# A change to a kernel

A Trainium2 kernel in Tile for eight cores. Each change is traced through the code before it is run; then its result is given, and at the end why.

## The inputs

From the reference program:

~~~python
D_MODEL = 1024
BATCH = 1
SEQ = 512
DEPTH = 2
CTX_LEN = 256
GRID_W = 64
EPS = 1e-6
D_CONV = 512
CONV_WIDTH = 31
GLA_HEADS = 4
GLA_DK = 64
GLA_DV = 128
GLA_QK = GLA_HEADS * GLA_DK
GLA_V = GLA_HEADS * GLA_DV
GLA_RANK = 16
GLA_GATE_NORM = 16.0
GLA_CHUNK = 64
ATT_HEADS = 8
ATT_KV_HEADS = 2
ATT_GROUP = ATT_HEADS // ATT_KV_HEADS
ATT_HD = 64
ATT_Q = ATT_HEADS * ATT_HD
ATT_KV = ATT_KV_HEADS * ATT_HD
ATT_BLOCK = 128
ROPE_AXIS_DIM = ATT_HD // 2
ROPE_THETA = 10000.0
IN_SPLITS = (D_CONV, D_CONV, D_CONV,
             GLA_QK, GLA_QK, GLA_V, GLA_V, GLA_RANK, GLA_RANK,
             ATT_Q, ATT_KV, ATT_KV, ATT_Q,
             D_MODEL, D_MODEL, D_MODEL)
N_IN = sum(IN_SPLITS)
kernel_name = 'hybrid_flow_block'
_drawn_inputs = setup_float32
def setup_float32(seed: int = 0) -> dict:
    key = jax.random.key(0)
    ks = jax.random.split(key, 22)
    def nrm(k, shape, s):
        return jax.random.normal(k, shape, jnp.float32) * s
    return {
        'x': nrm(ks[0], (BATCH, SEQ, D_MODEL), 1.0),
        'c': nrm(ks[1], (BATCH, D_MODEL), 1.0),
        'ctx': nrm(ks[2], (BATCH, CTX_LEN, D_MODEL), 1.0),
        'c_ctx': nrm(ks[3], (D_MODEL,), 1.0),
        'norm_g': 1.0 + nrm(ks[4], (DEPTH, D_MODEL), 0.02),
        'w_mod': nrm(ks[5], (DEPTH, D_MODEL, 3 * D_MODEL), 0.5 * D_MODEL ** -0.5),
        'b_mod': nrm(ks[6], (DEPTH, 3 * D_MODEL), 0.01),
        'w_in': nrm(ks[7], (DEPTH, D_MODEL, N_IN), D_MODEL ** -0.5),
        'b_in': nrm(ks[8], (DEPTH, N_IN), 0.01),
        'conv_dw_w': nrm(ks[9], (DEPTH, CONV_WIDTH, D_CONV), CONV_WIDTH ** -0.5),
        'conv_dw_b': nrm(ks[10], (DEPTH, D_CONV), 0.01),
        'conv_ln_g': 1.0 + nrm(ks[11], (DEPTH, D_CONV), 0.02),
        'conv_ln_b': nrm(ks[12], (DEPTH, D_CONV), 0.01),
        'w_conv_out': nrm(ks[13], (DEPTH, D_CONV, D_MODEL), D_CONV ** -0.5),
        'gla_w_gate': nrm(ks[14], (DEPTH, 2, GLA_RANK, GLA_QK), GLA_RANK ** -0.5),
        'gla_b_gate': nrm(ks[15], (DEPTH, 2, GLA_QK), 0.1),
        'gla_norm_g': 1.0 + nrm(ks[16], (DEPTH, GLA_DV), 0.02),
        'w_gla_out': nrm(ks[17], (DEPTH, GLA_V, D_MODEL), GLA_V ** -0.5),
        'q_norm_g': 1.0 + nrm(ks[18], (DEPTH, ATT_HD), 0.02),
        'k_norm_g': 1.0 + nrm(ks[19], (DEPTH, ATT_HD), 0.02),
        'w_attn_out': nrm(ks[20], (DEPTH, ATT_Q, D_MODEL), ATT_Q ** -0.5),
        'w_out': nrm(ks[21], (DEPTH, D_MODEL, D_MODEL), D_MODEL ** -0.5),
    }
def setup_float32(seed=0):
    import zlib
    import numpy as np
    out = dict(_drawn_inputs(seed))
    spreads = {}
    factors = {'ctx': 2.929,
     'c_ctx': 3.007,
     'norm_g': 8.0,
     'b_mod': 6.623,
     'b_in': 8.0,
     'conv_dw_b': 8.0,
     'conv_ln_g': 8.0,
     'conv_ln_b': 8.0,
     'gla_b_gate': 8.0,
     'gla_norm_g': 8.0,
     'q_norm_g': 8.0,
     'k_norm_g': 8.0}
    for name, (base, spread) in spreads.items():
        noise = np.random.default_rng([zlib.crc32(name.encode()), seed]).standard_normal(out[name].shape)
        drawn = base * np.exp(spread * noise) if base else spread * noise
        out[name] = jnp.asarray(drawn.astype(out[name].dtype))
    for name, factor in factors.items():
        out[name] = (out[name] * factor).astype(out[name].dtype)
    return out
def setup_inputs():
    return {k: jnp.asarray(v).astype(jnp.bfloat16) for k, v in setup_float32(0).items()}
~~~

## The kernel

This version passes the check below. Parts that the changes do not touch are left out, as marked.

~~~python
import ml_dtypes
import numpy as np
import concourse.bass as bass
from concourse import mybir
BF = mybir.dt.bfloat16
FH = mybir.dt.float16
F32 = mybir.dt.float32
ACT = mybir.ActivationFunctionType
OP = mybir.AluOpType
AX = mybir.AxisListType
P = 128
NC_ = 8
D = 1024
KT = 8
TX = 512
TC = 256
T = TX + TC
EPS = 1e-6
GROUPS = [list(range(8))]
C_QK, C_V, C_CONV, C_GATE, C_AG, C_Q, C_K, C_M = 0, 128, 256, 384, 512, 640, 768, 896
NCOL = 1280
R_B = 32
R_QKG, R_GNG, R_LNG, R_LNB, R_DWB = 52, 54, 56, 64, 72
A8 = ("core_a", "core_b", "hbm")
A4 = ("core_a", "core_b")
def input_shard_spec():
    return {
        "w_mod": (None, None, A8),
        "b_mod": (None, A8),
        "conv_dw_w": (None, None, A8),
        "conv_dw_b": (None, A8),
        "gla_w_gate": (None, None, None, A4),
        "gla_b_gate": (None, None, A4),
    }
def _tables():
# ... lines 36 to 38 left out
    same = (j // 64) == (i // 64)
# ... lines 40 to 46 left out
    for m in range(P):
        if m % 32 < 16:
            rot[m + 16, m] = -1.0
        else:
            rot[m - 16, m] = 1.0
    t = np.arange(TX)
    fr = 10000.0 ** (-np.arange(16, dtype=np.float32) / 16.0)
    ang = np.zeros((P, TX), np.float32)
    for p in range(P):
        d = p % 64
        pos = (t // 64) if d < 32 else (t % 64)
        ang[p] = pos.astype(np.float32) * fr[d % 16]
    f1 = np.concatenate([rot, eye], axis=1).astype(np.float32)
    f2 = np.concatenate([np.cos(ang), np.sin(ang)], axis=1).astype(np.float32)
    return b, f1, f2
LNX = "natural_log_exp_and_others"
EXT = "exp_and_others"
def kernel(tc, ins, outs):
# ... lines 65 to 77 left out
    with es:
        cst = es.enter_context(tc.sbuf_pool(name="cst", bufs=1))
        wk = es.enter_context(tc.sbuf_pool(name="wk", bufs=1))
        ps = es.enter_context(tc.psum_pool(name="ps", bufs=1))
        pinned = [True]
        class Pin:
            def __init__(self, e):
                self.e = e
            def __getattr__(self, name):
                f = getattr(self.e, name)
                def g(*a, **k):
                    r = f(*a, **k)
                    return tc.keep_in_program_order(r) if pinned[0] else r
                return g
        V, S, G, TE = Pin(nc.vector), Pin(nc.scalar), Pin(nc.gpsimd), Pin(nc.tensor)
        def preload(name):
            tc.keep_in_program_order(S.preload_act_table_set(name))
        def big(name, dt=F32):
            return ps.tile([P, 1024], dt, name=name, tag="big", bufs=3)
        def sml(name, dt=F32):
            return ps.tile([P, 512 if dt == F32 else 1024], dt, name=name, tag="sml", bufs=2)
        eyeh = cst.tile([P, P], FH, name="eyeh")
        rowt1 = wk.tile([32, P], BF, name="rowt1", tag="rowt1")
# ... lines 101 to 103 left out
        tb = cst.tile([P, bt.shape[1]], BF, name="tb")
        S.dma_start(out=tb[:], in_=bt_d[:, :])
        mF, mB, nmF, nmB, blk, eye = [tb[:, 128 * i:128 * i + 128] for i in range(6)]
        id2 = tb[:, 768:832]
        S.copy(out=eyeh[:], in_=eye)
        wmod = [None, None]
        def load_wmod(l, tag):
            wm = wk.tile([P, KT, 384], BF, name="wm", tag=tag)
            nc.sync.dma_start(out=wm[:], in_=ins["w_mod"][l].rearrange("(k p) n -> p k n", p=P))
            wmod[l] = wm
        load_wmod(0, "gay")
        bmod = wk.tile([1, 2, 384], BF, name="bmod")
        S.dma_start(out=bmod[:], in_=ins["b_mod"][:, :].unsqueeze(0))
        tf1 = cst.tile([P, ft1.shape[1]], F32, name="tf1")
        S.dma_start(out=tf1[:], in_=f1_d[:, :])
        rot, eyef = tf1[:, 0:128], tf1[:, 128:256]
        xn = wk.tile([P, 6, D], BF, name="xn", tag="h")
        for q_ in range(2):
            nc.sync.dma_start(out=xn[:, 2 * q_:2 * q_ + 2, :], in_=x_in[256 * q_:256 * q_ + 256, :].rearrange("(n p) d -> p n d", p=P))
        nc.sync.dma_start(out=xn[:, 4:6, :], in_=ctx_in.rearrange("(n p) d -> p n d", p=P))
        src_w = [w_in[l].rearrange("(k p) n -> p k n", p=P) for l in range(2)]
        hh_, kv_ = sp // 2, sp // 4
        SEG_A = ((C_QK, sp * 64 + 3104, 64), (C_QK + 64, kv_ * 64 + 3616, 64), (C_AG, sp * 64 + 3872, 64), (C_AG + 64, None, 32))
        SEG_B = ((C_V, sp * 64 + 2048, 64), (C_V + 64, kv_ * 64 + 3744, 64),
# ... lines 128 to 130 left out
        def load_seg(wt, l, segs):
            for dst, off, w in segs:
                src = src_w[l][:, :, 3072:3104] if off is None else src_w[l][:, :, bass.ds(off, w)]
                nc.sync.dma_start(out=wt[:, :, dst:dst + w], in_=src)
        def hold(ap, src):
            nc.gpsimd.tensor_copy(out=ap, in_=src)
        wt0 = cst.tile([P, KT, NCOL], BF, name="win0", tag="win")
        wins = [wt0]
        tf2 = cst.tile([P, ft2.shape[1]], F32, name="tf2")
        cosT, sinT = tf2[:, 0:512], tf2[:, 512:1024]
        rowa = wk.tile([16, P], BF, name="rowa")
        rowb = wk.tile([P, P], BF, name="rowb")
        G.memset(rowa[:], 0.0)
        G.memset(rowb[:], 0.0)
        wu = cst.tile([33, 2, P], BF, name="wu")
        G.memset(wu[:], 0.0)
        def brow(t_, r, c0, base, step, n, off, w=64):
            if n == 1:
                return G.dma_start(out=t_[r:r + 2, c0:c0 + w], in_=b_in[:, bass.ds(off + base, w)])
            return G.dma_start(out=t_[r:r + 2 * n, c0:c0 + w],
                        in_=b_in[:, base:base + step * n].rearrange("l (s c) -> s l c", s=n)[:, :, bass.ds(off, w)])
        def load_rows_a():
            h, kv = gp // 2, gp // 4
            brow(rowa, 0, 0, 3104, 0, 1, gp * 64)
            brow(rowa, 0, 64, 3616, 128, 2, kv * 64)
            brow(rowa, 4, 0, 3872, 0, 1, gp * 64)
            G.dma_start(out=rowa[4:6, 64:96], in_=b_in[:, 3072:3104])
            for d_ in range(2):
                G.dma_start(out=wu[16 * d_:16 * d_ + 16, :, 64 * d_:64 * d_ + 64], in_=ins["gla_w_gate"][:, d_].rearrange("l r c -> r l c"))
            G.dma_start(out=wu[32:33, :, :].rearrange("o l (d c) -> o l d c", d=2), in_=ins["gla_b_gate"][:, :, :].unsqueeze(0))
            brow(rowa, 2, 0, 2048, 0, 1, gp * 64)
        def load_rows_b():
            h = gp // 2
            (brow(rowb, R_B + 4, 0, 1536, 256, 2, h * 64))
            (G.dma_start(out=rowb[R_QKG:R_QKG + 2, 0:64], in_=ins["q_norm_g"][:, :]))
            (G.dma_start(out=rowb[R_QKG:R_QKG + 2, 64:128], in_=ins["k_norm_g"][:, :]))
            (G.dma_start(out=rowb[R_B + 8:R_B + 14, :],
                        in_=b_in[:, 4384:7456].rearrange("l (s c) -> s l c", s=3)[:, :, bass.ds(gp * 128, 128)]))
            (brow(rowb, R_B, 0, 0, 1024, 2, gp * 64))
            (brow(rowb, R_B, 64, 512, 2048, 2, gp * 64))
            (G.dma_start(out=rowb[0:31, :].rearrange("m (l c) -> m l c", l=2), in_=ins["conv_dw_w"][:, :, :].rearrange("l m c -> m l c")))
            (G.dma_start(out=rowb[R_DWB:R_DWB + 2, 0:64], in_=ins["conv_dw_b"][:, :]))
            (G.dma_start(out=rowb[R_GNG:R_GNG + 2, :], in_=ins["gla_norm_g"][:, :]))
            (G.dma_start(out=rowb[R_LNG:R_LNG + 8, :], in_=ins["conv_ln_g"].rearrange("l (k p) -> (l k) p", p=P)))
            (G.dma_start(out=rowb[R_LNB:R_LNB + 8, :], in_=ins["conv_ln_b"].rearrange("l (k p) -> (l k) p", p=P)))
        epsc = cst.tile([P, 4], F32, name="epsc")
# ... lines 177 to 181 left out
        hl = cst.tile([1, 4], BF, name="hl")
# ... lines 183 to 185 left out
        preload(LNX)
        t1 = sml("t1", BF)
        TE.transpose(t1[:, 0:32], rowt1[:, :], eye[0:32, 0:32])
        colA = cst.tile([P, 32], F32, name="colA")
        V.tensor_copy(out=colA[:], in_=t1[:, 0:32])
        cth = wk.tile([P, 16], F32, name="cth")
        V.tensor_scalar(out=cth[:], in0=colA[:, 0:16], scalar1=-80.0, scalar2=None, op0=OP.max)
        S.activation(cth[:], cth[:], ACT.Exp, scale=-1.0)
        V.tensor_scalar(out=cth[:], in0=cth[:], scalar1=1.0, scalar2=None, op0=OP.add)
        V.reciprocal(cth[:], cth[:])
        V.tensor_tensor(out=cth[:], in0=cth[:], in1=colA[:, 0:16], op=OP.mult)
        cs = cst.tile([P, KT, 4], FH, name="cs")
        V.tensor_copy(out=cs[:, :, 0:2], in_=cth[:].rearrange("p (j k) -> p k j", j=2))
        V.tensor_tensor(out=cs[:, :, 2:4], in0=cth[:].rearrange("p (j k) -> p k j", j=2), in1=cs[:, :, 0:2], op=OP.subtract)
        mevs = [None, None]
        def mod_k(l, pm, k):
            w = wmod[l][:, k, :] if l == 0 else wmod[l][k // 4][:, k % 4, :]
            TE.matmul(pm[0:4, 0:384], cs[:, k, :], w, start=(k == 0), stop=False)
            if k == KT - 1:
                TE.matmul(pm[0:4, 0:384], hl[:], bmod[:, l, :], start=False, stop=True)
        def mod_mine(l, pm):
            mine = wk.tile([4, 2, 384], FH, name="mmine", tag=f"mmine{l}")
            V.tensor_copy(out=mine[:, 0, :], in_=pm[0:4, 0:384])
            V.tensor_tensor(out=mine[:, 1, :], in0=pm[0:4, 0:384], in1=mine[:, 0, :], op=OP.subtract)
            return mine
        def mod_send(l, every, mine):
            with tc.collective(replica_groups=GROUPS, shared_outs=every, sems=2) as cc:
                incs = [cc.remote_dma_broadcast_einops(every[a_], mine[:, a_, :], remote_sem=cc.sems[a_], repeat="R p f -> S p R f") for a_ in range(2)]
                for a_ in range(2):
                    cc.wait_inc(cc.sems[a_], incs[a_], acquire=[every[a_]])
            mevs[l] = every
        def mod_cols(l, g0, g1, name):
            ev = mevs[l]
            pc = sml("pc")
            for g in range(g0, g1):
                for a_ in range(2):
                    TE.matmul(pc[:, 2 * g:2 * g + 2], ev[a_][:, g // 3, (g % 3) * P:(g % 3) * P + P], sel16[:], start=(a_ == 0), stop=(a_ == 1))
            m = cst.tile([P, g1 - g0, 2], F32, name=f"{name}{l}")
            V.tensor_copy(out=m[:].rearrange("p a b -> p (a b)"), in_=pc[:, 2 * g0:2 * g1])
            return m
        def mod_scale(l, m):
            A = cst.tile([P, KT, 2], F32, name=f"modA{l}")
            V.tensor_scalar(out=A[:], in0=m[:, 8:16, :], scalar1=1.0, scalar2=None, op0=OP.add)
            V.tensor_tensor(out=A[:], in0=A[:], in1=colA[:, 16 + 8 * l:24 + 8 * l].unsqueeze(2).to_broadcast([P, KT, 2]), op=OP.mult)
            return A
        def mod_recv(l):
            m = mod_cols(l, 0, 16, "mod")
            return m, mod_scale(l, m)
        def mod_gate_row():
            ev = mevs[1]
            gb = cst.tile([64, D], FH, name="gateb")
            pg = big("pg")
            for c0, c1, r, f in ((0, 256, 5, 128), (256, 512, 6, 0), (512, 640, 6, 256), (640, 1024, 7, 0)):
                for a_ in range(2):
                    TE.matmul(pg[0:64, c0:c1], selx[:], ev[a_][:, r, f:f + c1 - c0], start=(a_ == 0), stop=(a_ == 1))
            S.activation(gb[:], pg[0:64, :], ACT.Copy, scale=0.5)
            return gb
        sel16 = cst.tile([4, 2], FH, name="sel16")
        G.tensor_tensor(out=sel16[:], in0=eye[0:4, 0:2], in1=eye[0:4, 2:4], op=OP.add)
        selx = cst.tile([4, 64], FH, name="selx")
        G.tensor_copy(out=selx[:], in_=sel16[:, 0:1].to_broadcast([4, 64]))
        ss = wk.tile([P, 6], F32, name="ss")
        sqa = wk.tile([P, D], F32, name="sqa", tag="pe")
        sqv = wk.tile([P, D], F32, name="sqv", tag="pay")
        def sumsq(n):
            if n % 2:
                S.activation(sqa[:], xn[:, n, :], ACT.Square, accum_out=ss[:, n:n + 1])
            else:
                V.scalar_tensor_tensor(out=sqv[:], in0=xn[:, n, :], scalar=1.0, in1=xn[:, n, :], op0=OP.mult, op1=OP.mult, accum_out=ss[:, n:n + 1])
        sumsq(0)
        sumsq(1)
        pm0 = sml("pm")
        for k in range(KT):
            mod_k(0, pm0, k)
        mine0 = mod_mine(0, pm0)
        mod_send(0, [wk.tile([4, NC_, 384], FH, name=f"mevery{a_}", tag=f"he{a_}")[:] for a_ in range(2)], mine0)
# ... lines 262 to 266 left out
        for a_ in range(2):
            wm_ = wk.tile([P, 4, 384], BF, name="wm1", tag=("A1", "A2")[a_])
# ... lines 269 to 271 left out
        nc.sync.dma_start(out=tf2[:], in_=f2_d[:, :])
        load_seg(wt0, 0, SEG_B[6:])
        load_rows_b()
        for n in range(2, 6):
            sumsq(n)
        xT = wk.tile([P, KT, T], BF, name="xT", tag="xT")
        def xpose(src, idn, k, dt):
            tp = big("tp", dt) if k % 2 == 0 else sml("tp", dt)
            for n in range(6):
                TE.transpose(tp[:, n * P:(n + 1) * P], src[:, n, k * P:(k + 1) * P], idn)
            return tp
        def xT_k(k):
            tp = xpose(xn, eye, k, BF)
            (V.tensor_copy if k % 2 else S.copy)(out=xT[:, k, :], in_=tp[:, 0:T])
        xT_k(0)
        xT_k(1)
        lnr = wk.tile([P, 6], F32, name="lnr")
        S.activation(lnr[:], ss[:], ACT.Ln, bias=eps_c, scale=1.0 / D)
        rr = wk.tile([P, 6], F32, name="rr")
        S.activation(rr[:], lnr[:], ACT.Exp, scale=-0.5)
        xT_k(2)
        xr = wk.tile([P, 6, D], FH, name="xr", tag="xr")
        for n in range(6):
            V.tensor_scalar(out=xr[:, n, :], in0=xn[:, n, :], scalar1=rr[:, n:n + 1], scalar2=None, op0=OP.mult)
        xT_k(4)
        m_all = mod_cols(0, 0, 24, "mod")
        m0, g0 = m_all[:, 0:16, :], m_all[:, 16:24, :]
        A0 = mod_scale(0, m0)
        xT_k(3)
        xT_k(6)
        xT_k(5)
        xT_k(7)
        h = wk.tile([P, KT, T], FH, name="h", tag="h")
        whi = wk.tile([P, 2, KT, P], FH, name="whi", tag="pay")
        wlo = wk.tile([P, 2, KT, P], FH, name="wlo", tag="pe")
        wt = wins[0]
        pm1 = big("pm")
        for k in range(KT):
            tp = xpose(xr, eyeh[:], k, FH)
            mod_k(1, pm1, k)
            for (c0, c1, j) in ((0, TX, 0), (TX, T, 1)):
                if k % 2:
                    V.tensor_scalar(out=h[:, k, c0:c1], in0=tp[:, c0:c1], scalar1=A0[:, k, j:j + 1], scalar2=m0[:, k, j:j + 1], op0=OP.mult, op1=OP.add)
                else:
                    S.activation(h[:, k, c0:c1], tp[:, c0:c1], ACT.Identity, scale=A0[:, k, j:j + 1], bias=m0[:, k, j:j + 1])
        mine1 = mod_mine(1, pm1)
        rh = wk.tile([P, 2, 6], FH, name="rh")
        V.tensor_copy(out=rh[:, 0, :], in_=rr[:])
        V.tensor_tensor(out=rh[:, 1, :], in0=rr[:], in1=rh[:, 0, :], op=OP.subtract)
        t2 = sml("t2", BF)
        TE.transpose(t2[:, 0:16], rowa[:, :], eye[0:16, 0:16])
        cola = cst.tile([P, 16], F32, name="cola")
        V.tensor_copy(out=cola[:], in_=t2[:, 0:16])
        w32s = [wk.tile([P, KT, P], F32, name="w32", tag=("gay", "he0")[j]) for j in range(2)]
        for j in range(2):
            V.tensor_tensor(out=w32s[j][:], in0=wt[:, :, C_QK:C_QK + P], in1=A0[:, :, j:j + 1].to_broadcast([P, KT, P]), op=OP.mult)
            S.copy(out=whi[:, j], in_=w32s[j][:])
        shl = wk.tile([P, KT, 4], FH, name="shl")
        V.tensor_copy(out=shl[:, :, 0:2], in_=m0[:, 0:8, :])
        V.tensor_tensor(out=shl[:, :, 2:4], in0=m0[:, 0:8, :], in1=shl[:, :, 0:2], op=OP.subtract)
        ones16 = cst.tile([P, P], FH, name="ones16")
        onesb = cst.tile([P, P], BF, name="onesb")
        o512 = cst.tile([P, P], FH, name="o512")
        o512b = cst.tile([P, P], BF, name="o512b")
        o128b = cst.tile([P, P], BF, name="o128b")
        lrt = cst.tile([33, T], FH, name="lrt")
# ... lines 338 to 340 left out
        for a_ in range(2):
            dg = wk.tile([P, 6, P], FH, name="dg", tag=("A7", "A3")[a_])
            G.tensor_tensor(out=dg[:], in0=eyeh[:].unsqueeze(1).to_broadcast([P, 6, P]), in1=rh[:, a_, :].unsqueeze(2).to_broadcast([P, 6, P]), op=OP.mult)
            dgs.append(dg)
        vblk = cst.tile([P, 6, 2, 64], BF, name="vblk")
        G.memset(vblk[:], 0.0)
        av = cst.tile([P, 6, P], FH, name="av")
        G.memset(av[:, :, 64:128], 1.0)
        kA = cst.tile([65, T], FH, name="kA")
        G.memset(kA[64:65, :], 1.0)
        U = cst.tile([P, 544 + 288], FH, name="U")
        G.memset(U[:], 0.0)
        m65 = cst.tile([P, 6, 65], FH, name="m65")
        G.memset(m65[:], 0.0)
        sb = cst.tile([P, 12, 64], BF, name="sb")
        G.memset(sb[:], 0.0)
        taps = cst.tile([P, 2, 16], F32, name="taps")
# ... lines 358 to 360 left out
        col = cst.tile([P, P], F32, name="col")
        colh = cst.tile([P, P], F32, name="colh")
        dgws = [cst.tile([P, 16, 64], BF, name=f"dgw{l}") for l in range(2)]
        xres = [cst.tile([P, 4, 96], F32, name=f"xres{b}") for b in range(2)]
        def columns():
            t3 = sml("t3", BF)
            TE.transpose(t3[:, 0:P], rowb[:, :], eye)
            V.tensor_copy(out=col[:], in_=t3[:, 0:P])
            V.tensor_scalar(out=colh[:], in0=col[:], scalar1=0.5, scalar2=None, op0=OP.mult)
            V.tensor_copy(out=col[64:128, R_B + 4:R_B + 8], in_=col[0:64, R_B + 4:R_B + 8])
            for l in range(2):
                lo = 64 * l
                V.tensor_copy(out=taps[0:64, l, :], in_=col[lo:lo + 64, 0:31:2])
                V.tensor_copy(out=taps[64:128, l, 0:15], in_=col[lo:lo + 64, 1:30:2])
        def late_consts():
            for l in range(2):
                G.tensor_tensor(out=dgws[l][:], in0=id2.unsqueeze(1).to_broadcast([P, 16, 64]),
                                in1=taps[:, l, :].unsqueeze(2).to_broadcast([P, 16, 64]), op=OP.mult)
            for b in range(2):
                G.tensor_copy(out=xres[b][:, :, 0:64], in_=xT[:, 4 * b:4 * b + 4, bass.ds(gp * 64, 64)])
                G.tensor_copy(out=xres[b][:, :, 64:96], in_=xT[:, 4 * b:4 * b + 4, bass.ds(gp * 32 + TX, 32)])
        def load_wout(l, after=None):
            r = {}
            for nme in ("w_attn_out", "w_gla_out", "w_conv_out"):
                t_ = cst.tile([P, 4, D], BF, name=nme, tag=nme)
# ... lines 386 to 389 left out
            t_ = cst.tile([P, KT, D], BF, name="w_out", tag="w_out")
            if after is not None:
                hold(t_[0:4, 0, 0:1], after)
            nc.sync.dma_start(out=t_[:], in_=ins["w_out"][l].rearrange("(k p) n -> p k n", p=P))
            r["w_out"] = t_
            return r
        wouts = load_wout(0, A0[0:4, 0, 0:1])
        gateb_ = [None]
        xnat_ = []
        def layer(l, hsrc, xres, wo, gate2):
            last = l == 1
            wt = wins[l]
            nt = 64 if last else 96
            TQ = TX if last else T
            nq = TQ // P
            def hs(k, ctx):
                if l == 0:
                    return hsrc[:, k, TX:T] if ctx else hsrc[:, k, 0:TX]
                he_ = hsrc[k // 4]
                return he_[:, :, k % 4, 64:96] if ctx else he_[:, :, k % 4, 0:64]
            def bcol(g, lo=0, hi=P):
                return col[lo:hi, R_B + 2 * g + l:R_B + 2 * g + l + 1]
            def bcolh(g, lo=0, hi=P):
                return colh[lo:hi, R_B + 2 * g + l:R_B + 2 * g + l + 1]
            def acol(g, lo=0, hi=P):
                return cola[lo:hi, 2 * g + l:2 * g + l + 1]
            def proj(c0, n, full, name, alloc=big):
                pt = alloc(name)
                projk(pt, c0, n, full, range(KT))
                return pt
            def projk(pt, c0, n, full, ks):
                for k in ks:
                    w = wt[:, k, c0:c0 + n]
                    TE.matmul(pt[0:n, 0:TX], w, hs(k, 0), start=(k == 0), stop=(k == KT - 1))
                    if full:
                        TE.matmul(pt[0:n, TX:T], w, hs(k, 1), start=(k == 0), stop=(k == KT - 1))
            def v8(ap):
                return ap.rearrange("p (s t) -> p s t", s=NC_)
            def emit2(fn, j, dst):
                fn(dst[:, :, j, 0:64], 0, TX)
                if not last:
                    fn(dst[:, :, j, 64:96], TX, T)
            def exchange(d3, s3):
                with tc.collective(replica_groups=GROUPS, shared_outs=[d3], sems=1) as cc:
                    (recv,) = cc.sems
                    inc = cc.remote_dma_broadcast_einops(d3, s3, remote_sem=recv, rearrange="R p S f -> S p R f")
                    cc.wait_inc(recv, inc, acquire=[d3])
            PT_TAG = "xT"
# ... lines 438 to 449 left out
            qk = wk.tile([P, T], F32, name="qk", tag="A1")
            gqk = wk.tile([P, 1], F32, name="gqk")
            agx = wk.tile([64, T], FH, name="agx", tag="agx")
            vT = wk.tile([P, T], FH, name="vT", tag="aB")
            gv = wk.tile([P, 6, 64], FH, name="gv")
            def values():
                pv = proj(C_V, P, True, "pv")
                S.activation(vT[:], pv[:, 0:T], ACT.Identity, bias=acol(1))
            def values_t():
                pvt = sml("pvt", FH)
                for n in range(6):
                    TE.transpose(pvt[:, n * P:(n + 1) * P], vT[:, n * P:(n + 1) * P], eyeh[:])
                pvv = pvt[:, 0:T].rearrange("p (n c) -> p n c", c=P)
                V.tensor_copy(out=gv[:], in_=pvv[:, :, 0:64])
                V.tensor_copy(out=av[:, :, 0:64], in_=pvv[:, :, 64:128])
                G.tensor_copy(out=vblk[0:64, :, 0, :], in_=gv[0:64, :, :])
                G.tensor_copy(out=vblk[64:128, :, 1, :], in_=gv[64:128, :, :])
            l1 = wk.tile([P, 6, P], FH, name="l1", tag="A6")
            mn = wk.tile([P, 6, P], FH, name="mn", tag="A5")
            def zgate():
                pz = big("pz")
                for n in range(6):
                    TE.matmul(pz[:, n * P:(n + 1) * P], lrt[:, n * P:(n + 1) * P], wu[:, l, :], start=True, stop=True)
                la = wk.tile([P, T], F32, name="la", tag="A4")
                S.activation(la[:], pz[:, 0:T], ACT.Abs)
                S.activation(la[:], la[:], ACT.Exp, scale=-1.0)
                S.activation(l1[:].rearrange("p n c -> p (n c)"), la[:], ACT.Ln, bias=one_c)
                V.tensor_scalar(out=mn[:].rearrange("p n c -> p (n c)"), in0=pz[:, 0:T], scalar1=0.0, scalar2=None, op0=OP.min)
            V.tensor_scalar(out=agx[:, 0:TQ], in0=pa[0:64, 0:TQ], scalar1=acol(2, 0, 64), scalar2=0.5, op0=OP.add, op1=OP.mult)
            sq = wk.tile([P, T], FH, name="sq", tag="sq")
            if l == 0:
# ... lines 481 to 489 left out
                Rb = wk.tile([P, T], F32, name="Rb", tag="A8")
                S.copy(out=Rb[:], in_=prb[:, 0:T])
                bq0 = wk.tile([P, 2], F32, name="bq0")
                V.tensor_scalar(out=bq0[:], in0=pb[:, 0:2], scalar1=acol(0), scalar2=None, op0=OP.add)
                bq = wk.tile([P, 2], F32, name="bq")
# ... lines 495 to 519 left out
            rs = wk.tile([P, T], F32, name="rs", tag="A7")
# ... lines 521 to 529 left out
            qn = wk.tile([P, T], F32, name="qn", tag="A4")
            V.scalar_tensor_tensor(out=qn[:], in0=qk[:], scalar=gqk[:, 0:1], in1=rs[:], op0=OP.mult, op1=OP.mult)
            qc = wk.tile([P, TX], F32, name="qc", tag="A8")
            G.tensor_tensor(out=qc[:], in0=qn[:, 0:TX], in1=cosT, op=OP.mult)
            E2 = wk.tile([P, T], F32, name="E2", tag="A3")
            E1 = wk.tile([P, T], F32, name="E1", tag="A2")
            dec = wk.tile([P, 12], F32, name="dec")
# ... lines 537 to 540 left out
            decs = wk.tile([P, 12], F32, name="decs")
# ... lines 542 to 544 left out
            kin = wk.tile([P, T], BF, name="kin", tag="kin")
            V.scalar_tensor_tensor(out=kin[:], in0=pk[:, 0:T], scalar=bcol(3), in1=E2[:], op0=OP.add, op1=OP.mult)
            def half(name):
                return sml(name) if last else big(name)
            preload(EXT)
            pc = proj(C_CONV, P, not last, "pc", half)
            agt = wk.tile([64, T], FH, name="agt", tag="agt")
            sg = wk.tile([64, T], FH, name="sg", tag="A7")
# ... lines 553 to 566 left out
            qin = wk.tile([P, T], BF, name="qin", tag="qin")
            V.scalar_tensor_tensor(out=qin[:, 0:TQ], in0=pq[:, 0:TQ], scalar=bcol(2), in1=E1[:, 0:TQ], op0=OP.add, op1=OP.mult)
            rsn = wk.tile([P, TX], F32, name="rsn", tag="A6")
            V.tensor_tensor(out=rsn[:], in0=pr[:, 0:TX], in1=sinT, op=OP.mult)
            V.tensor_tensor(out=qn[:, 0:TX], in0=qc[:], in1=rsn[:], op=OP.add)
            qA = wk.tile([65, T], FH, name="qA", tag="qA")
            V.tensor_copy(out=qA[0:64, 0:TQ], in_=qn[0:64, 0:TQ])
            S.copy(out=kA[0:64, :], in_=qn[64:128, :])
            kT = wk.tile([P, 6, P], BF, name="kT", tag="kT")
            V.tensor_copy(out=kT[:].rearrange("p n c -> p (n c)"), in_=ptk[:, 0:T])
            pgt = proj(C_GATE, P, not last, "pgt", half)
            gth = wk.tile([P, T], FH, name="gth", tag="A7")
            S.activation(gth[:, 0:TQ], pgt[:, 0:TQ], ACT.Tanh, scale=0.5, bias=bcolh(1))
            if l == 0:
                q2 = wk.tile([P, T], FH, name="q2", tag="q2")
                k2 = wk.tile([P, T], FH, name="k2", tag="k2")
                kh = wk.tile([P, T], FH, name="kh", tag="aF")
# ... lines 584 to 588 left out
            gx = wk.tile([P, T], FH, name="gx", tag="A8")
# ... lines 590 to 597 left out
            y = wk.tile([P, 12, 64], F32, name="y", tag="A5")
            def chain(s):
                if s == 0:
                    V.tensor_copy(out=y[:, 1, :], in_=pcn[:, 0:64])
                else:
                    V.scalar_tensor_tensor(out=y[:, s + 1, :], in0=y[:, s, :], scalar=decs[:, s - 1:s], in1=pcn[:, s * 64:(s + 1) * 64], op0=OP.mult, op1=OP.add)
            gay = wk.tile([P, NC_, 5, nt], FH, name="gay", tag="gay")
            mx = wk.tile([P, 6], F32, name="mx")
            pns = {}
            def score_n(n):
                pn = big("pn")
                if n < 4:
                    TE.matmul(pn[:, 0:TX], qA[0:64, n * P:(n + 1) * P], kA[0:64, 0:TX], start=True, stop=True)
                TE.matmul(pn[:, TX:T], qA[0:64, n * P:(n + 1) * P], kA[0:64, TX:T], start=True, stop=True)
                pns[n] = pn
            def rowmax(n):
                V.tensor_reduce(out=mx[:, n:n + 1], in_=pns[n][:, (0 if n < 4 else TX):T], axis=AX.X, op=OP.max)
            def merge_gate(j):
                pm_ = proj(C_M + j * P, P, not last, "pm_", half)
                emit2(lambda o, a, b: S.activation(o, v8(pm_[:, a:b]), ACT.Tanh, scale=0.5, bias=bcolh(4 + j)), 1 + j, gay)
            score_n(0)
            for s in range(0, 3):
# ... lines 620 to 623 left out
            for s in range(3, 7):
                chain(s)
            emit2(lambda o, a, b: V.scalar_tensor_tensor(out=o, in0=v8(gth[:, a:b]), scalar=1.0, in1=v8(gx[:, a:b]), op0=OP.add, op1=OP.mult), 0, gay)
            for s in range(7, 11):
                chain(s)
# ... lines 629 to 636 left out
            merge_gate(2)
            if not last:
                score_n(4)
                score_n(5)
# ... lines 641 to 643 left out
            aF = wk.tile([P, 6, P], FH, name="aF", tag="aF")
            aB = wk.tile([P, 6, P], FH, name="aB", tag="aB")
            V.tensor_scalar(out=m65[:, 0:nq, 64:65], in0=mx[:, 0:nq].unsqueeze(2), scalar1=-1.0, scalar2=None, op0=OP.mult)
            for p0, mk, dst in ((0, mF, aF), (64, mB, aB)):
                pg = half("pg2")
                for n in range(nq):
                    TE.matmul(pg[:, n * P:(n + 1) * P], kin[p0:p0 + 64, n * P:(n + 1) * P], qin[p0:p0 + 64, n * P:(n + 1) * P], start=True, stop=True)
                V.tensor_tensor(out=dst[:, 0:nq, :], in0=pg[:, 0:TQ].rearrange("p (n c) -> p n c", c=P),
                                in1=mk.unsqueeze(1).to_broadcast([P, nq, P]), op=OP.mult)
            pmr = half("pmr")
            for n in range(nq):
                TE.matmul(pmr[0:65, n * P:(n + 1) * P], m65[:, n, :], eye, start=True, stop=True)
            V.tensor_copy(out=qA[64:65, 0:TQ], in_=pmr[64:65, 0:TQ])
            V.scalar_tensor_tensor(out=agx[:, 0:TQ], in0=agt[:, 0:TQ], scalar=1.0, in1=agx[:, 0:TQ], op0=OP.add, op1=OP.mult)
            preload(LNX)
            if l == 0:
                mev1 = wk.tile([4, 2, NC_, 384], FH, name="mev1", tag="h")
                mod_send(1, [mev1[:, a_] for a_ in range(2)], mine1)
            pcv = half("pcv")
            for off, c0, c1 in ((0, 0, TX), (544, TX, T)):
                if c0 >= TQ:
                    continue
                for mm in range(16):
                    TE.matmul(pcv[0:64, c0:c1], dgws[l][:, mm, :], U[:, off + 2 * mm:off + 2 * mm + c1 - c0], start=(mm == 0), stop=(mm == 15))
            emit2(lambda o, a, b: V.tensor_scalar(out=o[0:64], in0=v8(pcv[0:64, a:b]), scalar1=col[0:64, R_DWB + l:R_DWB + l + 1], scalar2=None, op0=OP.add), 4, gay)
            po = half("po")
            for n in range(nq):
                c = n * P
                TE.matmul(po[0:64, c:c + P], gv[:, n, :], aF[:, n, :], start=True, stop=False)
                TE.matmul(po[0:64, c:c + P], gv[:, n, :], aB[:, n, :], start=False, stop=False)
                for q_ in range(2):
                    TE.matmul(po[0:64, c + 64 * q_:c + 64 * q_ + 64], sb[:, 2 * n + q_, :], qin[:, c + 64 * q_:c + 64 * q_ + 64], start=False, stop=(q_ == 1))
            emit2(lambda o, a, b: S.activation(o[64:128], v8(po[0:64, a:b]), ACT.Copy, scale=1.0 / 16), 4, gay)
            ge = wk.tile([P, NC_, 5, nt], FH, name="ge", tag="xr")
            exchange(ge[:].rearrange("p r a t -> p r (a t)"), gay[:].rearrange("p s a t -> p s (a t)"))
            def pair(name, tags, dt=FH):
                return [wk.tile([P, 4, nt], dt, name=f"{name}{b}", tag=tags[b]) for b in range(2)]
            if not last:
                gatx = pair("gatx", ("A1", "A2"), F32)
                for b in range(2):
                    for c0, c1, j in ((0, 64, 0), (64, 96, 1)):
                        G.tensor_scalar(out=gatx[b][:, :, c0:c1], in0=gate2[:, 4 * b:4 * b + 4, j:j + 1].to_broadcast([P, 4, c1 - c0]), scalar1=0.5, scalar2=None, op0=OP.mult)
            PT = wk.tile([P, 6, T], FH, name="PT", tag="xT")
            pO = big("pO")
            kts = (4, 5, 0, 1, 2, 3)
            def pv_(i):
                kt = kts[i]
                if i < 2 and not last:
                    TE.matmul(pO[:, TX:T], av[:, kt, :], PT[:, kt, TX:T], start=(i == 0), stop=(i == 1))
                TE.matmul(pO[:, 0:TX], av[:, kt, :], PT[:, kt, 0:TX], start=(i == 0), stop=(i == 5))
            rc = wk.tile([64, T], F32, name="rc", tag="A5")
            rch = wk.tile([64, T], FH, name="rch", tag="A8")
            pay = wk.tile([64, NC_, nt], FH, name="pay", tag="pay")
            def recip(c0, c1):
                S.activation(rc[:, c0:c1], pO[64:128, c0:c1], ACT.Ln)
                S.activation(rch[:, c0:c1], rc[:, c0:c1], ACT.Exp, scale=-1.0)
            def payload(c0, c1, t0, t1):
                V.tensor_tensor(out=agx[:, c0:c1], in0=agx[:, c0:c1], in1=rch[:, c0:c1], op=OP.mult)
                V.tensor_tensor(out=pay[:, :, t0:t1], in0=v8(pO[0:64, c0:c1]), in1=v8(agx[:, c0:c1]), op=OP.mult)
            for i, kt in enumerate(kts):
                pS = big("pS") if (not last or kt % 2) else sml("pS1")
                nn = T if (kt >= 4 and not last) else TX
                for c0, c1 in ((0, TX), (TX, T)):
                    if c0 >= nn:
                        continue
                    TE.matmul(pS[:, c0:c1], kA[:, kt * P:(kt + 1) * P], qA[:, c0:c1], start=True, stop=(l == 1))
                    if l == 0:
                        TE.matmul(pS[:, c0:c1], k2[:, kt * P:(kt + 1) * P], q2[:, c0:c1], start=False, stop=True)
                S.activation(PT[:, kt, 0:nn], pS[:, 0:nn], ACT.Exp)
                if i >= 2:
                    pv_(i - 2)
                if i == 3 and not last:
                    recip(TX, T)
                    payload(TX, T, 64, 96)
# ... lines 718 to 720 left out
            oT = wk.tile([P, 4, nt], FH, name="oT", tag="aB")
            gG = wk.tile([P, 4, nt], FH, name="gG", tag="kT")
            gA = wk.tile([P, 4, nt], FH, name="gA", tag="kst")
            for r in range(2):
                V.tensor_copy(out=oT[64 * r:64 * r + 64], in_=ge[64:128, r::2, 4, :])
            osq = wk.tile([P, 4, nt], BF, name="osq", tag="kh")
            S.activation(osq[:], oT[:], ACT.Square)
            recip(0, TX)
            for r in range(2):
                V.tensor_scalar(out=gG[64 * r:64 * r + 64], in0=ge[64:128, r::2, 0, :], scalar1=col[64 * r:64 * r + 64, R_GNG + l:R_GNG + l + 1], scalar2=None, op0=OP.mult)
                V.tensor_copy(out=gA[64 * r:64 * r + 64], in_=ge[0:64, r::2, 0, :])
            pmu = sml("pmu")
            for R in range(8):
                TE.matmul(pmu[:, 0:nt], o512[0:64, :], ge[0:64, R, 4, :], start=(R == 0), stop=(R == 7))
            mu = wk.tile([P, nt], F32, name="mu", tag="mu")
            V.tensor_copy(out=mu[:], in_=pmu[:, 0:nt])
            prm = sml("prm")
            TE.matmul(prm[:, 0:nW], o128b[:], osq[:].rearrange("p k t -> p (k t)"), start=True, stop=True)
            orl = wk.tile([P, 4, nt], F32, name="orl", tag="A3")
            ors = wk.tile([P, 4, nt], FH, name="ors", tag="hm0")
            orlf, orsf = (t_[:].rearrange("p k t -> p (k t)") for t_ in (orl, ors))
            S.activation(orlf, prm[:, 0:nW], ACT.Ln, bias=eps_c, scale=256.0)
            S.activation(orsf, orlf, ACT.Exp, scale=-0.5, bias=ln16_c)
            if l == 0:
                m1, A1 = mod_recv(1)
                gateb_[0] = mod_gate_row()
            cd = wk.tile([P, 4, nt], F32, name="cd", tag="kin")
            for r in range(2):
                (V, G)[r].tensor_tensor(out=cd[64 * r:64 * r + 64], in0=ge[0:64, r::2, 4, :], in1=mu[0:64].unsqueeze(1).to_broadcast([64, 4, nt]), op=OP.subtract)
            csq = wk.tile([P, 4, nt], BF, name="csq", tag="sq")
            S.activation(csq[:], cd[:], ACT.Square)
            pvr = sml("pvr")
            for k in range(4):
                TE.matmul(pvr[:, 0:nt], o512b[:], csq[:, k, :], start=(k == 0), stop=(k == 3))
            crs = wk.tile([P, nt], F32, name="crs", tag="crs")
            S.activation(crs[:], pvr[:, 0:nt], ACT.Ln, bias=eps_c)
            S.activation(crs[:], crs[:], ACT.Exp, scale=-0.5)
            payload(0, TX, 0, 64)
            pe = wk.tile([64, NC_, nt], FH, name="pe", tag="pe")
            exchange(pe[:], pay[:])
            V.tensor_tensor(out=ors[:], in0=oT[:], in1=ors[:], op=OP.mult)
            gT = wk.tile([P, 4, nt], FH, name="gT", tag="aF")
            V.tensor_tensor(out=gT[:], in0=ors[:], in1=gG[:], op=OP.mult)
            cn = wk.tile([P, 4, nt], FH, name="cn", tag="agt")
            V.tensor_tensor(out=cn[:], in0=cd[:], in1=crs[:].unsqueeze(1).to_broadcast([P, 4, nt]), op=OP.mult)
            aT = wk.tile([P, 4, nt], FH, name="aT", tag="qA")
            for r in range(2):
                V.tensor_copy(out=aT[64 * r:64 * r + 64], in_=pe[:, r::2, :])
            for k in range(4):
                lg, lb = (col[:, r_ + 4 * l + k:r_ + 4 * l + k + 1] for r_ in (R_LNG, R_LNB))
                if k < 3:
                    V.tensor_scalar(out=cn[:, k, :], in0=cn[:, k, :], scalar1=lg, scalar2=lb, op0=OP.mult, op1=OP.add)
                else:
                    S.activation(cn[:, k, :], cn[:, k, :], ACT.Identity, scale=lg, bias=lb)
            if l == 0:
                wt1 = cst.tile([P, KT, NCOL], BF, name="win1", tag="win")
# ... lines 777 to 780 left out
            cth_ = wk.tile([P, 4, nt], F32, name="cth_", tag="qin")
            ct16 = wk.tile([P, 4, nt], FH, name="ct16", tag="hm1")
            V.tensor_scalar(out=ct16[:], in0=cn[:], scalar1=-43.0, scalar2=None, op0=OP.max)
            S.activation(cth_[:], ct16[:], ACT.Exp, scale=-1.0)
            S.activation(cth_[:], cth_[:], ACT.Ln, bias=one_c)
            S.activation(ct16[:], cth_[:], ACT.Exp, scale=-1.0)
            def branch(src, wn, name):
                r_ = []
                for b in range(2):
                    py = big(name)[:, 0:4 * nt].rearrange("p (q t) -> p q t", q=4)
                    for q_ in range(4):
                        for k in range(4):
                            TE.matmul(py[:, q_, :], wo[wn][:, k, (4 * b + q_) * P:(4 * b + q_ + 1) * P], src[:, k, :], start=(k == 0), stop=(k == 3))
                    r_.append(py)
                return r_
            def geh(slot, b):
                return ge[:, 4 * b:4 * b + 4, slot, :]
            def merge(dst, slot, src):
                for b in range(2):
                    V.scalar_tensor_tensor(out=dst[b][:], in0=geh(slot, b), scalar=1.0, in1=src[b], op0=OP.add, op1=OP.mult)
            accg = pair("accg", ("A4", "A6"))
            merge(accg, 2, branch(gT, "w_gla_out", "pyg"))
            V.tensor_tensor(out=cn[:], in0=cn[:], in1=gA[:], op=OP.mult)
            cT = wk.tile([P, 4, nt], FH, name="cT", tag="agx2")
# ... lines 805 to 815 left out
            if last:
                fins = [wk.tile([64, 512], BF, name=f"fin{hh}", tag=f"fin{hh}") for hh in range(2)]
                alls = [cst.tile([64, NC_, 512], BF, name=f"alls{hh}", tag=("win", "w_conv_out")[hh]) for hh in range(2)]
                with tc.collective(replica_groups=GROUPS, shared_outs=[a_[:] for a_ in alls], sems=2) as cc:
                    incs = []
                    for hh in range(2):
                        pf = sml("pf")
                        for k in range(8):
                            TE.matmul(pf[0:64, :], mT[k // 4][:, k % 4, :], wo["w_out"][:, k, hh * 512:hh * 512 + 512], start=(k == 0), stop=(k == 7))
                        tf_ = wk.tile([64, 512], F32, name="tf_", tag=("A2", "A3")[hh])
                        V.tensor_tensor(out=tf_[:], in0=pf[0:64, :], in1=gateb_[0][:, hh * 512:hh * 512 + 512], op=OP.mult)
                        V.tensor_tensor(out=fins[hh][:], in0=tf_[:], in1=xnat_[0][:, hh * 512:hh * 512 + 512], op=OP.add)
                        incs.append(cc.remote_dma_broadcast_einops(alls[hh][:], fins[hh][:], remote_sem=cc.sems[hh], repeat="R p f -> S p R f"))
                    for hh in range(2):
                        cc.wait_inc(cc.sems[hh], incs[hh], acquire=[alls[hh][:]])
                for hh in range(2):
                    nc.sync.dma_start(out=out[0].rearrange("(r p) d -> p r d", p=64)[:, :, hh * 512:hh * 512 + 512], in_=alls[hh][:])
                return None
            hx = wk.tile([P, 16 * nt + D], F32, name="hx", tag="h")
            aem = hx[:, 0:16 * nt].rearrange("p (a k t) -> p a k t", a=4, k=4)
            xnat = hx[0:64, 16 * nt:]
            AE = [aem[:, b] for b in range(2)]
            ME = [aem[:, 2 + b] for b in range(2)]
            for b in range(2):
                for src_, dst_ in ((A1, AE), (m1, ME)):
                    for c0, c1, j in ((0, 64, 0), (64, 96, 1)):
                        G.tensor_copy(out=dst_[b][:, :, c0:c1], in_=src_[:, 4 * b:4 * b + 4, j:j + 1].to_broadcast([P, 4, c1 - c0]))
            x2 = xres
            x2q = pair("x2q", ("sq", "kh"), BF)
            xa = pair("xa", ("A5", "A3"), F32)
            pst = sml("pst")
            for b in range(2):
                px = big("px")[:, 0:4 * nt].rearrange("p (q t) -> p q t", q=4)
                for k4 in range(2) if b == 0 else (None,):
                    for q_ in range(4):
                        for k in range(8) if k4 is None else range(4 * k4, 4 * k4 + 4):
                            TE.matmul(px[:, q_, :], wo["w_out"][:, k, (4 * b + q_) * P:(4 * b + q_ + 1) * P], mT[k // 4][:, k % 4, :], start=(k == 0 and (q_ == 0 or k4 is None)), stop=(k == 7 and (q_ == 3 or k4 is None)))
                V.tensor_tensor(out=gatx[b][:], in0=px, in1=gatx[b][:], op=OP.mult)
# ... lines 854 to 859 left out
            r2 = wk.tile([P, nt], F32, name="r2")
# ... lines 861 to 872 left out
            he = [wk.tile([P, NC_, 4, nt], FH, name=f"he{b}", tag=f"he{b}") for b in range(2)]
# ... lines 874 to 887 left out
~~~

## The check

Each version is built for the chip and then run in the instruction-level simulator with its race detector on. The run must end, and the outputs must be finite and agree with the reference within bounds. A version can fail by a data race, a semaphore race, a deadlock, NaN or inf, wrong values, a read of memory that it has not written, or a refusal by the build. The simulator fills memory that was never written with NaN and refuses most reads of bytes that still belong to an earlier tile. Tile gives a tile its slot at its first write; tiles of one tag take their slots in the order in which the code first writes them, while other ready work may be reordered; a deadlock over slots is found when the kernel is built.

## Change 1, to the kernel above

~~~diff
--- before.py
+++ after.py
@@ -214,13 +214,15 @@
                 for a_ in range(2):
                     cc.wait_inc(cc.sems[a_], incs[a_], acquire=[every[a_]])
             mevs[l] = every
-        def mod_cols(l, g0, g1, name):
+        def mod_cols_mm(l, g0, g1):
             ev = mevs[l]
             pc = sml("pc")
             for g in range(g0, g1):
                 for a_ in range(2):
                     TE.matmul(pc[:, 2 * g:2 * g + 2], ev[a_][:, g // 3, (g % 3) * P:(g % 3) * P + P], sel16[:], start=(a_ == 0), stop=(a_ == 1))
-            m = cst.tile([P, g1 - g0, 2], F32, name=f"{name}{l}")
+            return pc
+        def mod_cols_ev(l, g0, g1, pc):
+            m = cst.tile([P, g1 - g0, 2], F32, name=f"mod{l}")
             V.tensor_copy(out=m[:].rearrange("p a b -> p (a b)"), in_=pc[:, 2 * g0:2 * g1])
             return m
         def mod_scale(l, m):
@@ -228,16 +230,15 @@
             V.tensor_scalar(out=A[:], in0=m[:, 8:16, :], scalar1=1.0, scalar2=None, op0=OP.add)
             V.tensor_tensor(out=A[:], in0=A[:], in1=colA[:, 16 + 8 * l:24 + 8 * l].unsqueeze(2).to_broadcast([P, KT, 2]), op=OP.mult)
             return A
-        def mod_recv(l):
-            m = mod_cols(l, 0, 16, "mod")
-            return m, mod_scale(l, m)
-        def mod_gate_row():
+        def mod_gate_mm():
             ev = mevs[1]
-            gb = cst.tile([64, D], FH, name="gateb")
             pg = big("pg")
             for c0, c1, r, f in ((0, 256, 5, 128), (256, 512, 6, 0), (512, 640, 6, 256), (640, 1024, 7, 0)):
                 for a_ in range(2):
                     TE.matmul(pg[0:64, c0:c1], selx[:], ev[a_][:, r, f:f + c1 - c0], start=(a_ == 0), stop=(a_ == 1))
+            return pg
+        def mod_gate_ev(pg):
+            gb = cst.tile([64, D], FH, name="gateb")
             S.activation(gb[:], pg[0:64, :], ACT.Copy, scale=0.5)
             return gb
         sel16 = cst.tile([4, 2], FH, name="sel16")
@@ -252,8 +253,8 @@
                 S.activation(sqa[:], xn[:, n, :], ACT.Square, accum_out=ss[:, n:n + 1])
             else:
                 V.scalar_tensor_tensor(out=sqv[:], in0=xn[:, n, :], scalar=1.0, in1=xn[:, n, :], op0=OP.mult, op1=OP.mult, accum_out=ss[:, n:n + 1])
-        sumsq(0)
-        sumsq(1)
+        for n in range(6):
+            sumsq(n)
         pm0 = sml("pm")
         for k in range(KT):
             mod_k(0, pm0, k)
@@ -272,48 +273,44 @@
         nc.sync.dma_start(out=tf2[:], in_=f2_d[:, :])
         load_seg(wt0, 0, SEG_B[6:])
         load_rows_b()
-        for n in range(2, 6):
-            sumsq(n)
         xT = wk.tile([P, KT, T], BF, name="xT", tag="xT")
         def xpose(src, idn, k, dt):
             tp = big("tp", dt) if k % 2 == 0 else sml("tp", dt)
             for n in range(6):
                 TE.transpose(tp[:, n * P:(n + 1) * P], src[:, n, k * P:(k + 1) * P], idn)
             return tp
-        def xT_k(k):
+        def xT_k(k, on_dve):
             tp = xpose(xn, eye, k, BF)
-            (V.tensor_copy if k % 2 else S.copy)(out=xT[:, k, :], in_=tp[:, 0:T])
-        xT_k(0)
-        xT_k(1)
+            (V.tensor_copy if on_dve else S.copy)(out=xT[:, k, :], in_=tp[:, 0:T])
         lnr = wk.tile([P, 6], F32, name="lnr")
         S.activation(lnr[:], ss[:], ACT.Ln, bias=eps_c, scale=1.0 / D)
         rr = wk.tile([P, 6], F32, name="rr")
         S.activation(rr[:], lnr[:], ACT.Exp, scale=-0.5)
-        xT_k(2)
         xr = wk.tile([P, 6, D], FH, name="xr", tag="xr")
         for n in range(6):
             V.tensor_scalar(out=xr[:, n, :], in0=xn[:, n, :], scalar1=rr[:, n:n + 1], scalar2=None, op0=OP.mult)
-        xT_k(4)
-        m_all = mod_cols(0, 0, 24, "mod")
+        for k in (0, 2, 4, 6):
+            xT_k(k, False)
+        pm1 = sml("pm")
+        for k in range(KT):
+            mod_k(1, pm1, k)
+        pc0 = mod_cols_mm(0, 0, 24)
+        m_all = mod_cols_ev(0, 0, 24, pc0)
         m0, g0 = m_all[:, 0:16, :], m_all[:, 16:24, :]
         A0 = mod_scale(0, m0)
-        xT_k(3)
-        xT_k(6)
-        xT_k(5)
-        xT_k(7)
         h = wk.tile([P, KT, T], FH, name="h", tag="h")
         whi = wk.tile([P, 2, KT, P], FH, name="whi", tag="pay")
         wlo = wk.tile([P, 2, KT, P], FH, name="wlo", tag="pe")
         wt = wins[0]
-        pm1 = big("pm")
         for k in range(KT):
             tp = xpose(xr, eyeh[:], k, FH)
-            mod_k(1, pm1, k)
             for (c0, c1, j) in ((0, TX, 0), (TX, T, 1)):
                 if k % 2:
                     V.tensor_scalar(out=h[:, k, c0:c1], in0=tp[:, c0:c1], scalar1=A0[:, k, j:j + 1], scalar2=m0[:, k, j:j + 1], op0=OP.mult, op1=OP.add)
                 else:
                     S.activation(h[:, k, c0:c1], tp[:, c0:c1], ACT.Identity, scale=A0[:, k, j:j + 1], bias=m0[:, k, j:j + 1])
+        for k in (1, 3, 5, 7):
+            xT_k(k, True)
         mine1 = mod_mine(1, pm1)
         rh = wk.tile([P, 2, 6], FH, name="rh")
         V.tensor_copy(out=rh[:, 0, :], in_=rr[:])
@@ -685,21 +682,23 @@
                         G.tensor_scalar(out=gatx[b][:, :, c0:c1], in0=gate2[:, 4 * b:4 * b + 4, j:j + 1].to_broadcast([P, 4, c1 - c0]), scalar1=0.5, scalar2=None, op0=OP.mult)
             PT = wk.tile([P, 6, T], FH, name="PT", tag="xT")
             pO = big("pO")
+            pOc = None if last else sml("pOc")
             kts = (4, 5, 0, 1, 2, 3)
             def pv_(i):
                 kt = kts[i]
                 if i < 2 and not last:
-                    TE.matmul(pO[:, TX:T], av[:, kt, :], PT[:, kt, TX:T], start=(i == 0), stop=(i == 1))
+                    TE.matmul(pOc[:, 0:TC], av[:, kt, :], PT[:, kt, TX:T], start=(i == 0), stop=(i == 1))
                 TE.matmul(pO[:, 0:TX], av[:, kt, :], PT[:, kt, 0:TX], start=(i == 0), stop=(i == 5))
             rc = wk.tile([64, T], F32, name="rc", tag="A5")
             rch = wk.tile([64, T], FH, name="rch", tag="A8")
             pay = wk.tile([64, NC_, nt], FH, name="pay", tag="pay")
             def recip(c0, c1):
-                S.activation(rc[:, c0:c1], pO[64:128, c0:c1], ACT.Ln)
+                src = pOc[64:128, 0:TC] if c0 else pO[64:128, 0:TX]
+                S.activation(rc[:, c0:c1], src, ACT.Ln)
                 S.activation(rch[:, c0:c1], rc[:, c0:c1], ACT.Exp, scale=-1.0)
             def payload(c0, c1, t0, t1):
                 V.tensor_tensor(out=agx[:, c0:c1], in0=agx[:, c0:c1], in1=rch[:, c0:c1], op=OP.mult)
-                V.tensor_tensor(out=pay[:, :, t0:t1], in0=v8(pO[0:64, c0:c1]), in1=v8(agx[:, c0:c1]), op=OP.mult)
+                V.tensor_tensor(out=pay[:, :, t0:t1], in0=v8(pOc[0:64, 0:TC] if c0 else pO[0:64, 0:TX]), in1=v8(agx[:, c0:c1]), op=OP.mult)
             for i, kt in enumerate(kts):
                 pS = big("pS") if (not last or kt % 2) else sml("pS1")
                 nn = T if (kt >= 4 and not last) else TX
@@ -742,8 +741,8 @@
             S.activation(orlf, prm[:, 0:nW], ACT.Ln, bias=eps_c, scale=256.0)
             S.activation(orsf, orlf, ACT.Exp, scale=-0.5, bias=ln16_c)
             if l == 0:
-                m1, A1 = mod_recv(1)
-                gateb_[0] = mod_gate_row()
+                pc1 = mod_cols_mm(1, 0, 16)
+                pg1 = mod_gate_mm()
             cd = wk.tile([P, 4, nt], F32, name="cd", tag="kin")
             for r in range(2):
                 (V, G)[r].tensor_tensor(out=cd[64 * r:64 * r + 64], in0=ge[0:64, r::2, 4, :], in1=mu[0:64].unsqueeze(1).to_broadcast([64, 4, nt]), op=OP.subtract)
@@ -755,12 +754,17 @@
             crs = wk.tile([P, nt], F32, name="crs", tag="crs")
             S.activation(crs[:], pvr[:, 0:nt], ACT.Ln, bias=eps_c)
             S.activation(crs[:], crs[:], ACT.Exp, scale=-0.5)
+            if l == 0:
+                gateb_[0] = mod_gate_ev(pg1)
             payload(0, TX, 0, 64)
             pe = wk.tile([64, NC_, nt], FH, name="pe", tag="pe")
             exchange(pe[:], pay[:])
             V.tensor_tensor(out=ors[:], in0=oT[:], in1=ors[:], op=OP.mult)
             gT = wk.tile([P, 4, nt], FH, name="gT", tag="aF")
             V.tensor_tensor(out=gT[:], in0=ors[:], in1=gG[:], op=OP.mult)
+            if l == 0:
+                m1 = mod_cols_ev(1, 0, 16, pc1)
+                A1 = mod_scale(1, m1)
             cn = wk.tile([P, 4, nt], FH, name="cn", tag="agt")
             V.tensor_tensor(out=cn[:], in0=cd[:], in1=crs[:].unsqueeze(1).to_broadcast([P, 4, nt]), op=OP.mult)
             aT = wk.tile([P, 4, nt], FH, name="aT", tag="qA")
~~~

### Trace

1. The diff, hunk by hunk.
 - `mod_cols` splits into `mod_cols_mm` (PSUM tag "sml") and `mod_cols_ev` (`cst` tile `mod{l}`).
 - `mod_recv` goes. `mod_gate_row` splits into `mod_gate_mm` (tag "big") and `mod_gate_ev` (`gateb`).
 - `sumsq(2..5)` moves ahead of `pm0`; it touches `xn`, `ss`, `sqa`, `sqv`.
 - `xT_k` gets an engine flag. `xT_k` for 0, 2, 4, 6 stays before the modulation; 1, 3, 5, 7 go after the `h` loop. It touches `xn` (tag "h"), `xT`, and PSUM "big" or "sml".
 - `pm1` goes from "big" to "sml", and its eight `mod_k(1, ...)` run before `mod_cols_mm(0, 0, 24)`.
 - `pOc`, a new "sml" tile, takes the context columns of `pO`; `recip` and `payload` follow.
 - The layer-0 calls become `pc1`, `pg1`, then `mod_gate_ev` before `payload(0, TX, ...)` and `mod_cols_ev` after `gT`.

2. Split helpers: names and shapes. `m_all` is named `mod0` with shape [P, 24, 2], `m1` is `mod1` with [P, 16, 2], as under the old `f"{name}{l}"` with "mod". The evacuation reads `pc[:, 0:48]` and `pc[:, 0:32]`, exactly the columns the matmuls write. `pg[0:64, 0:1024]` is covered by 0–256, 256–512, 512–640, 640–1024. Within one bank the pairs open and close in turn on disjoint columns, so the bit clearing that the Trainium skill's PSUM page describes for `first_mm` cannot hit an open group. Nothing is lost here.

3. `sumsq` for n = 0..5 before `pm0`. Each call writes `ss[:, n:n+1]` and reads `xn[:, n, :]`. `xn` is filled by three sync DMAs issued earlier in the code, the last for slices 4:6. The tags "pe" and "pay" of `sqa` and `sqv` are next taken by `wlo` and `whi`, later still. All six columns exist before `S.activation(lnr[:], ss[:], ...)`. The move only delays `mod_mine(0, pm0)`.

4. `pm1` in "sml", two slots of one bank each. Does holding it starve the tag? `pm1` takes one slot until `mod_mine(1, pm1)`. `pc0` takes the other and is freed by `m_all`'s copy. Then odd `tp` tiles k = 1, 3, 5, 7 pass through that single slot, each freed by its V evacuation into `h`. Slots come from a free pool: in the base, the "big" tiles were written in the order tp0, pm1, tp2, tp4, tp6, and a strict rotation over three would have given tp6 the slot of the still open `pm1`. So one free slot suffices, provided each evacuation into `h` can run. The "big" tag has three slots for tp0, tp2, tp4, with tp6 waiting for the evacuation of tp0. The operands of `mod_k(1, ...)`, `wmod[1]`, are assigned in partly omitted lines before this point.

5. Moved `xT_k`. The reads are `TE.transpose(tp[:, n * P:(n + 1) * P], src[:, n, k * P:(k + 1) * P], idn)` with `src = xn`. The declaration is `xn = wk.tile([P, 6, D], BF, name="xn", tag="h")`, and the other tile is `h = wk.tile([P, KT, T], FH, name="h", tag="h")`. Pool `wk` has `bufs=1`, so both share one slot: `xn` is 6·1024·2 = 12288 bytes per partition and `h` is 8·768·2 = 12288. Question: who reads `xn` after the first write of `h`?
 Before the change, the last readers of `xn` were the transposes of `xT_k(7)`, ahead of the `h` loop. After it, `for k in (1, 3, 5, 7): xT_k(k, True)` stands behind the loop, and those 24 transposes read `xn`.

6. Running it by hand. The release of `xn` depends on all its accessors, hence on the transposes of `xT_k(7, True)`. The first write of `h` is `S.activation(h[:, 0, 0:TX], tp[:, 0:TX], ACT.Identity, ...)`; it needs the slot and waits for that release.
 TE meanwhile: k = 0 fills a "big" slot; k = 1 fills the one free "sml" slot (the other belongs to `pm1`); k = 2 fills a second "big" slot. k = 3 needs an "sml" slot. The tile of k = 1 is freed only by `V.tensor_scalar(out=h[:, 1, ...])`, which writes `h` and so waits for the slot too. `pm1` is freed only by `mod_mine`, which V reaches after its writes to `h`. TE therefore stops at k = 3.
 The transposes of `xT_k(1, True)` come after k = 7 on the same engine, and `TE` is a `Pin` wrapper with `pinned = [True]`.

7. Could reordering break the circle? Suppose the pin were lifted in an unseen line. The `tp` of `xT_k(1, True)` is an "sml" tile, and tiles of one tag are first written in code order, so it follows the `tp` tiles of k = 3, 5, 7 from `xr`. Those need the k = 1 tile freed, which needs a write to `h`. The circle stays: `h` slot ← `xn` release ← `xT_k(7)` transposes ← "sml" slot ← evacuation into `h`. It is independent of timing.
 Could it show as stale reads of `xn` instead? That would require `h` to get the slot while an accessor of `xn` is outstanding, which the release rule excludes.

8. `pOc`, layer 0. Its first write comes at i = 2 through `pv_(0)`, its last at i = 3 through `pv_(1)`, and `recip(TX, T)` with `payload(TX, T, 64, 96)` read it in that same trip. Columns 0:256 match `rc[:, 512:768]`. The `pS` tiles of layer 0 are all "big", and no printed "sml" tile lies between. In layer 1 `pOc` is None and only `c0 = 0` calls occur in the printed lines. Lines 718 to 720 are left out. This hunk holds.

9. `pc1` and `pg1`. `pc1` holds one "sml" slot up to `mod_cols_ev`; `pvr` takes the other after `prm` is read by S. `pg1` and `pO` hold two of three "big" slots, and no further "big" tile is written before `mod_gate_ev`. `A1` and `m1` exist before `hx` uses them. No wait runs backwards.

10. Weighing. The one fault found is the circular wait over tag "h" of step 6; it lies on every schedule, involves slots, and is met when the slots are assigned at the build, before any value is computed. The forecast is a deadlock.

Verdict before the run: it deadlocks (chance of passing: 3 in 100).

### Result

The version deadlocked.

~~~text
concourse.bass_interp.DeadlockException: Deadlock detected!
Tile h_341 (needed by I-351, InstActivation from kernel.py::89) is waiting for a slot of tag 'h' (without tag= or offset=, a tile's tag is its name) of pool 'wk' (bufs=1); all of that tag's slots are held by xn_121.
Tile tp_371 (needed by I-372, InstMatmult from kernel.py::89) is waiting for a slot of tag 'sml' of pool 'ps' (bufs=2); all of that tag's slots are held by pm_277, tp_353.
If the tiles on a line above must be live at the same time, raise bufs= for their tag or give some of them another tag.
Core 0, ins I-352, InstActivation from kernel.py::89 deadlocked waiting for instruction I-351, InstActivation from kernel.py::89 to start in instruction I-352
Core 0, ins I-361, InstTensorScalarPtr from kernel.py::89 deadlocked waiting for instruction I-360, InstTensorScalarPtr from kernel.py::89 to start in instruction I-361
Core 0, ins I-375, InstMatmult from kernel.py::89 deadlocked waiting for instruction I-373, InstMatmult from concourse/ker
~~~

## Trying a fix

Steps 5 to 7 found this: `h_341` lacks the "h" slot held by `xn_121`, and `tp_371` lacks an "sml" slot held by `pm_277` and `tp_353`; the message is cut at `concourse/ker`. A repair must place every `xn` transpose ahead of the `h` loop; a second tag would cost 12288 bytes per partition.

~~~diff
--- before.py
+++ after.py
@@ -299,4 +299,6 @@
         m0, g0 = m_all[:, 0:16, :], m_all[:, 16:24, :]
         A0 = mod_scale(0, m0)
+        for k in (1, 3, 5, 7):
+            xT_k(k, True)
         h = wk.tile([P, KT, T], FH, name="h", tag="h")
         whi = wk.tile([P, 2, KT, P], FH, name="whi", tag="pay")
@@ -310,6 +312,4 @@
                 else:
                     S.activation(h[:, k, c0:c1], tp[:, c0:c1], ACT.Identity, scale=A0[:, k, j:j + 1], bias=m0[:, k, j:j + 1])
-        for k in (1, 3, 5, 7):
-            xT_k(k, True)
         mine1 = mod_mine(1, pm1)
         rh = wk.tile([P, 2, 6], FH, name="rh")
~~~

After `m_all` frees `pc0`, the four odd tiles pass through the "sml" slot that `pm1` leaves, each freed by a copy into `xT` that needs no `h`. Then `xn` has no reader left and `h` can be written. No tile or byte is added. The remaining risk is a second fault hidden behind this one, in `pOc`, `pc1` or `pg1` near the left-out lines 718 to 720; steps 8 and 9 find none, so a pass is likely. Chance of passing: 89 in 100.

The patched version passed the check.

The pass confirms that `h` gets its slot once the odd transposes stand ahead of the loop; no hunk was tested alone, and the patched version was not run on a chip. The patch cures the fault but gives up the place of the odd `xT_k` behind the loop. "A repair must place every `xn` transpose ahead" is too strong: by the printed lines `xn` could take the "w_out" tag of `cst`, whose 16384 bytes already hold its 12288, since `load_wout` stands after the loop and would wait for the last read of `xn`.

## Why change 1 failed

Pool `wk` has `bufs=1`, and with one slot to a tag `h` gets it only when every accessor of `xn` is done. The message reports this wait, and the two declarations with `tag="h"` show the shared slot. The change put the last transposes of `xn` behind the loop that writes `h`, and those transposes need "sml" slots that only evacuations into `h` can free, so the waits form a circle. Before the change, order in the code protected these lines: `xT_k(7)`, the last to read `xn`, stood before the loop that writes `h`.

On a chip. The build stops while the instructions are being ordered, so no program exists and nothing reaches a chip.

The trace in hindsight. Step 1 slips in saying that `xT_k` for 6 stays before the modulation: the earlier kernel called `xT_k(6)` after `A0 = mod_scale(0, m0)`, and the change moved it ahead. Nothing in the forecast rests on that. Steps 5 and 6 decided the case and hold. Step 7 showed that reordering cannot open the circle. Its reason is loose for k = 3: with the pins lifted, `mod_mine` could free the slot of `pm1` for that tile, but k = 5 would still need the k = 1 or k = 3 tile to be evacuated into `h`. The patched version keeps the new `pm1`, `pOc`, `pc1` and `pg1`, so its pass agrees with steps 2, 3, 4, 8 and 9 in the simulator, without testing any of them alone. Step 4 leaned on left-out lines for `wmod[1]`, and step 8 named lines left out.

To carry over. When reads of a tile are moved behind other work, check whether that work first writes a later tile of the same tag that needs the earlier tile's slot, which with `bufs=1` it always does, and whether the moved reads wait, through engine order or through slots of another tag, for work that needs those writes.
